# A change to a kernel

A Trainium2 kernel in raw Bass. Each change is traced through the code before it is run; then its result is given, and at the end why.

## The inputs

From the reference program:

~~~python
D_MODEL = 1024
BATCH = 1
SEQ = 256
DEPTH = 2
CHUNK = 64
Q_BLOCK = 128
D_FF = 2816
C_CONV = 512
CONV_WIDTH = 31
N_HEADS = 8
NOPE_DIM = 64
ROPE_DIM = 32
QK_DIM = NOPE_DIM + ROPE_DIM
V_DIM = 64
Q_LORA = 256
KV_LORA = 256
ROPE_THETA = 10000.0
EPS = 1e-6
D_IN = 2 * C_CONV + Q_LORA + KV_LORA + ROPE_DIM + 2 * D_MODEL
kernel_name = 'hybrid_conformer_mla_gated'
_drawn_inputs = setup_inputs
def setup_inputs(seed: int = 0) -> dict:
    key = jax.random.key(seed)
    ks = jax.random.split(key, 32)
    def nrm(k, shape, fan_in):
        return jax.random.normal(k, shape, jnp.float32) * fan_in ** -0.5
    def gain(k, shape):
        return 1.0 + 0.05 * jax.random.normal(k, shape, jnp.float32)
    def small(k, shape, s):
        return s * jax.random.normal(k, shape, jnp.float32)
    x = jax.random.normal(ks[0], (BATCH, SEQ, D_MODEL), jnp.float32)
    offset = jax.random.randint(ks[1], (BATCH, 1), 0, 1024, dtype=jnp.int32)
    positions = offset + jnp.arange(SEQ, dtype=jnp.int32)[None, :]
    return {
        'x': x,
        'positions': positions,
        'ffn1_norm': gain(ks[2], (DEPTH, D_MODEL)),
        'ffn1_w_gate': nrm(ks[3], (DEPTH, D_MODEL, D_FF), D_MODEL),
        'ffn1_w_up': nrm(ks[4], (DEPTH, D_MODEL, D_FF), D_MODEL),
        'ffn1_w_down': nrm(ks[5], (DEPTH, D_FF, D_MODEL), D_FF),
        'mix_norm': gain(ks[6], (DEPTH, D_MODEL)),
        'w_in': nrm(ks[7], (DEPTH, D_MODEL, D_IN), D_MODEL),
        'gate_bias': small(ks[8], (DEPTH, 2, D_MODEL), 0.1),
        'conv_w': nrm(ks[9], (DEPTH, CONV_WIDTH, C_CONV), CONV_WIDTH),
        'conv_b': small(ks[10], (DEPTH, C_CONV), 0.02),
        'conv_ln_g': gain(ks[11], (DEPTH, C_CONV)),
        'conv_ln_b': small(ks[12], (DEPTH, C_CONV), 0.02),
        'w_conv_out': nrm(ks[13], (DEPTH, C_CONV, D_MODEL), C_CONV),
        'cq_norm': gain(ks[14], (DEPTH, Q_LORA)),
        'ckv_norm': gain(ks[15], (DEPTH, KV_LORA)),
        'w_uq': nrm(ks[16], (DEPTH, Q_LORA, N_HEADS * QK_DIM), Q_LORA),
        'w_ukv': nrm(ks[17], (DEPTH, KV_LORA, N_HEADS * (NOPE_DIM + V_DIM)), KV_LORA),
        'q_norm': gain(ks[18], (DEPTH, QK_DIM)),
        'k_norm': gain(ks[19], (DEPTH, QK_DIM)),
        'w_mla_out': nrm(ks[20], (DEPTH, N_HEADS * V_DIM, D_MODEL), N_HEADS * V_DIM),
        'w_out': nrm(ks[21], (DEPTH, D_MODEL, D_MODEL), D_MODEL),
        'ffn2_norm': gain(ks[22], (DEPTH, D_MODEL)),
        'ffn2_w_gate': nrm(ks[23], (DEPTH, D_MODEL, D_FF), D_MODEL),
        'ffn2_w_up': nrm(ks[24], (DEPTH, D_MODEL, D_FF), D_MODEL),
        'ffn2_w_down': nrm(ks[25], (DEPTH, D_FF, D_MODEL), D_FF),
    }
def setup_inputs(seed=0):
    import zlib
    import numpy as np
    out = dict(_drawn_inputs(seed))
    spreads = {}
    factors = {'gate_bias': 3.198,
     'conv_b': 2.993,
     'conv_ln_b': 6.404,
     'cq_norm': 8.0,
     'ckv_norm': 7.192,
     'q_norm': 8.0,
     'k_norm': 8.0}
    for name, (base, spread) in spreads.items():
        noise = np.random.default_rng([zlib.crc32(name.encode()), seed]).standard_normal(out[name].shape)
        drawn = base * np.exp(spread * noise) if base else spread * noise
        out[name] = __import__('jax').numpy.asarray(drawn.astype(out[name].dtype))
    for name, factor in factors.items():
        out[name] = (out[name] * factor).astype(out[name].dtype)
    return out
~~~

## The kernel

This version passes the check below. Parts that the changes do not touch are left out, as marked.

~~~python
from contextlib import ExitStack
import numpy as np
import concourse.bass as bass
from concourse import mybir
ALU = mybir.AluOpType
ACT = mybir.ActivationFunctionType
AX = mybir.AxisListType
F32 = mybir.dt.float32
F32R = mybir.dt.float32r
BF16 = mybir.dt.bfloat16
I32 = mybir.dt.int32
U16 = mybir.dt.uint16
P = 128
DEPTH = 2
D = 1024
SEQ = 256
TT = SEQ // P
# ... lines 18 to 22 left out
CT = C // P
W = 31
H = 8
NOPE, ROPE, VD = 64, 32, 64
# ... lines 27 to 40 left out
U_FFN = 3 * NCH
# ... lines 42 to 44 left out
UM = U_FFN
assert U_LAYER % RING == 0 and U_LAYER % RAW == 0
M_PR, M_C01, M_UQ, M_UKV, M_C23, M_G, M_MLA, M_CO, M_WO = 0, 2, 4, 5, 6, 8, 16, 18, 20
# ... lines 48 to 78 left out
def trunk(nc, a):
    with ExitStack() as ctx:
        def sb(name, shape, dt=F32):
# ... lines 82 to 90 left out
        gThi = sb("gThi", [P, 4, SEQ], F32R)
        gTlo = sb("gTlo", [P, 4, SEQ], F32R)
# ... lines 93 to 96 left out
        vtok = sb("vtok", [P, TT, H, VD])
# ... lines 98 to 100 left out
        pT = sb("pT", [P, 2, 3 * P])
        bias = sb("bias", [P, C])
        mask = sb("mask", [P, SEQ])
        ident = sb("ident", [P, P])
        stats = sb("stats", [P, TT, 6])
# ... lines 106 to 138 left out
        prob = tail.rearrange("p (t k) -> p t k", t=TT)
        ctok = cu[:, :, W - 1:W - 1 + SEQ].rearrange("p (t a) n -> p t a n", t=TT)
        gain_rows = [cacc[0:DEPTH * KD, f, 0:P] for f in range(2)]
        bank = ctx.enter_context(nc.psum_tensor("bank", [P, 8, 512], F32))
# ... lines 143 to 183 left out
        acc_done = sem("acc_done")
# ... lines 185 to 211 left out
        qkt_ready = sem("qkt_ready")
        s_done = sem("s_done")
        max_ready = sem("max_ready")
# ... lines 215 to 217 left out
        pt_done = sem("pt_done")
        pt_ready = sem("pt_ready")
        pv_done = sem("pv_done")
        ot_hi = sem("ot_hi")
        ot_lo = sem("ot_lo")
        tap = sem("tap")
        conv_turned = sem("conv_turned")
        ln_stats = sem("ln_stats")
# ... lines 226 to 235 left out
        co_done = sem("co_done")
# ... lines 237 to 274 left out
        def _(sp):
# ... lines 276 to 279 left out
            def gate_up(l, f, c, c0, h):
                u0 = unit_gu(f, c0, h)
                dst = raw[:, slot(u0, RAW), 0:2048].rearrange("p (k g n) -> p k g n", k=4, g=2)
                rows = slice(4 * h * P, 4 * (h + 1) * P)
# ... lines 284 to 302 left out
            def first_quarter(u, q, landed):
                c, h = u // 2, u % 2
                dst = raw[:, slot(u, RAW), 0:2048].rearrange("p (k g n) -> p k g n", k=4, g=2)
                rows = slice((4 * h + 2 * q) * P, (4 * h + 2 * q + 2) * P)
                sp.wait_ge(wlo_ready, u + 1)
                for g, w in enumerate((wg[0], wu[0])):
                    sp.dma_start(dst[:, 2 * q:2 * q + 2, g, :],
                                 w[0, rows, c * FC:(c + 1) * FC].rearrange("(k p) n -> p k n", p=P)).then_inc(landed, 16)
# ... lines 311 to 377 left out
            for h in range(2):
                sp.wait_ge(last_new, h + 1)
                sp.dma_start(a["out"][0, P:SEQ, h * 512:(h + 1) * 512], x[:, 1, h * 512:(h + 1) * 512]).then_inc(stored, 16)
# ... lines 381 to 383 left out
        def _(pool):
            nc.gpsimd.memset(ident[:, :], 0.0).then_inc(const_ready, 1)
# ... lines 386 to 392 left out
            def norm(l, n):
                for t in range(TT):
                    pool.wait_ge(ms_ready, per_norm(l, n, t))
                    root(rs[:, t:t + 1], ms[:, t:t + 1]).then_inc(rs_ready, 1)
# ... lines 397 to 495 left out
        def _(pe):
# ... lines 497 to 504 left out
            def turn_factors(f):
                n = DEPTH * KD
                pe.wait_ge(fgain_landed[f], 16)
                nc.tensor.transpose(bank[:, f, 0:n], gain_rows[f], ident[0:n, 0:n]).then_inc(fgain_turned, 1)
            def hT(k, t=None):
# ... lines 510 to 515 left out
            def norm(l, n, t):
                if n == 1:
                    pe.wait_ge(h_ready, l * TT + t + 1)
                else:
                    pe.wait_ge(x_new, l * 6 + (n * TT + t + 1))
                for h in range(2):
                    if t:
                        pe.wait_ge(nlo, per_norm_half(l, n, 0, h))
                    for k in range(4):
                        o = (4 * h + k) * P
                        rows = htok[:, t * D + o:t * D + o + P] if n == 1 else x[:, t, o:o + P]
                        ins = nc.tensor.transpose(bank[:, 6 + h, k * P:(k + 1) * P], rows, ident[:, :])
                    ins.then_inc(ntr, 1)
            def ffn(l, f):
# ... lines 530 to 583 left out
                def first_gate_up():
                    for h in range(2):
                        for q in range(2):
# ... lines 587 to 590 left out
                            elif (h, q) == (0, 1):
                                first_turn(1, 1)
                                turn_factors(1)
                            elif (h, q) == (1, 1):
# ... lines 595 to 597 left out
                def second_gate_up(t):
                    for h in range(2):
                        for k in range(4):
                            if t == 0 and k == 0:
                                pe.wait_ge(first_lo, 3 + h)
                            elif t == 0 and k == 2:
                                unit_waits(pe, 0, 2 + h)
                            ins = products(gu_bank(1, t), hT(4 * h + k, t), wt(2 + h, 2048, 4, k, slice(0, 2 * FC)),
# ... lines 606 to 608 left out
                        elif h == 1:
                            ins.then_inc(gu_done, 1)
                def turn(c, t):
                    pe.wait_ge(gu_ready, per_ffn(l, f, c, t))
                    for k in range(2):
                        ins = nc.tensor.transpose(bank[:, 6 + t, k * P:(k + 1) * P], gu[:, t, k * P:(k + 1) * P],
                                                  ident[:, :])
                    ins.then_inc(gtr, 1)
                def down(c, c0, t, last=False, between=None):
# ... lines 618 to 623 left out
                    for k, m in order:
                        if between and (k, m) == (1, 0):
                            between()
# ... lines 627 to 634 left out
                    elif last:
                        ins.then_inc(acc_done, 1)
                def first():
# ... lines 638 to 644 left out
                    else:
                        gate_up(0, 0, 0, between=lambda: norm(l, n, 1))
# ... lines 647 to 654 left out
                def last():
                    c = NCH - 1
                    for t in range(TT):
# ... lines 658 to 661 left out
                        if t == 1 and (l, f) != (DEPTH - 1, 1):
                            pe.wait_ge(glo, per_ffn(l, f, c, 1))
                            norm(l + f, 1 - f, 0)
# ... lines 665 to 672 left out
            def latents_turn(l):
                for j in range(2):
                    pe.wait_ge(pr_norm, l + 1)
                    for k in range(2):
                        for t in range(TT):
                            o = (k * TT + t) * P
                            ins = nc.tensor.transpose(bank[:, 6 + j, o:o + P],
                                                      pr[:, t, (2 * j + k) * P:(2 * j + k + 1) * P], ident[:, :])
                    ins.then_inc(lat_tr, 1)
            def conv_in(l, j, base, b0, between=None):
                for g in range(2):
                    u = UM + base + g
                    unit_waits(pe, l, u)
                    for ct in range(2):
                        if between and (g, ct) == (1, 0):
                            between(l)
                        for k in range(KD):
                            ins = products(bank[:, b0 + g, ct * SEQ:(ct + 1) * SEQ],
                                           wt(u, 2048, KD, k, slice(ct * P, (ct + 1) * P)), hT(k),
                                           start=(k == 0), stop=(k == KD - 1))
                    ins.then_inc(unit_free, 1)
            def head_turn(l, h):
                if h == 0:
                    pe.wait_ge(pool_step, (l + 1) * N_ROT)
                    pe.wait_ge(qk_norm, l + 1)
                else:
                    pe.wait_ge(qkt_ready, l * (2 * H) + 2 * h)
                for j, tok in enumerate((qtok, ktok)):
                    for t in range(TT):
                        o = j * SEQ + t * P
                        ins = nc.tensor.transpose(bank[0:QK, 4, o:o + P], tok[:, t, h, :], ident[:, :])
                ins.then_inc(qkt_done, 1)
            def head_scores(l, h):
                pe.wait_ge(qkt_ready, l * (2 * H) + 2 * h + 2)
                if h:
                    pe.wait_ge(max_ready, l * (2 * H) + 2 * h)
                q = qkT[0:QK, h % 2, :]
                nc.tensor.matmul(bank[:, 5, 0:P], q[:, 0:P], q[:, SEQ:SEQ + P], start=True, stop=True)
                nc.tensor.matmul(bank[:, 5, P:3 * P], q[:, P:2 * P], q[:, SEQ:2 * SEQ], start=True,
# ... lines 712 to 741 stand in the diff
                                           start=(i == 0 and k == 0), stop=(i == units - 1 and k == 1))
                    if t == 1:
                        ins.then_inc(unit_free, 1)
                    elif i == units - 1:
                        ins.then_inc(done, 1)
            def conv_turn(l, t):
# ... lines 748 to 754 stand in the diff
                pe.wait_ge(ln_ready, (l + 1) * TT)
                for ct in range(CT):
                    for t in range(TT):
                        o = (ct % 2) * SEQ + t * P
                        ins = nc.tensor.transpose(bank[:, 6 + ct // 2, o:o + P],
                                                  ctok[:, t, ct // 2, (ct % 2) * P:(ct % 2 + 1) * P], ident[:, :])
                ins.then_inc(ln_turned, 1)
            def mixer(l):
                for t in range(TT):
                    for h in range(2):
                        u = UM + M_PR + h
# ... lines 766 to 768 left out
                        for k in range(4):
                            if (t, h, k) == (0, 1, 2):
                                norm(l, 1, 1)
                            for m in range(2):
                                ins = products(bank[:, 2 * t + m, 0:PR // 2], hT(4 * h + k, t),
# ... lines 774 to 777 left out
                        elif h == 1:
                            ins.then_inc(pr_done, 1)
                conv_in(l, 0, M_C01, 4, between=latents_turn)
                for t in range(TT):
                    if t == 0:
                        unit_waits(pe, l, UM + M_UQ)
                        pe.wait_ge(lat_lo, l * 4 + 2)
                        pe.wait_ge(pr_ready, (l + 1) * 2)
                    for k in range(2):
                        for b, c0, c1 in q_pieces(t):
                            ins = products(b, gT(k, t), wt(UM + M_UQ, 2 * H * QK, 2, k, slice(c0, c1)),
                                           start=(k == 0), stop=(k == 1))
                    ins.then_inc(unit_free if t else q_done, 1)
                for t in range(TT):
                    if t == 0:
                        unit_waits(pe, l, UM + M_UKV)
                        pe.wait_ge(lat_lo, l * 4 + 4)
                        pe.wait_ge(cu_ready, l * 2 + 1)
                    for k in range(2):
                        for m in range(2):
                            ins = products(bank[:, 3 + 2 * t + m, :], gT(2 + k, t),
                                           wt(UM + M_UKV, 2048, 2, k, slice(m * 512, (m + 1) * 512)),
# ... lines 800 to 803 left out
                for u8 in range(8):
                    g, kh = u8 // 2, u8 % 2
                    b0 = 2 if g % 2 == 0 else 0
# ... lines 807 to 817 stand in the diff
                            if g == 1:
                                pe.wait_ge(cu_ready, l * 2 + 2)
                            elif g > 1:
# ... lines 821 to 851 stand in the diff
                def y_turn(t):
                    for h in range(2):
                        pe.wait_ge(y_ready, l * 4 + t * 2 + h + 1)
                        for k in range(4):
                            o = (4 * h + k) * P
                            ins = nc.tensor.transpose(bank[:, 2 * t + h, k * P:(k + 1) * P], gates[:, t, o:o + P],
# ... lines 858 to 869 stand in the diff
            pe.wait_ge(const_ready, 4)
            turn_factors(0)
            keep_busy(1)
# ... lines 873 to 877 left out
        def _(act):
            def split(l, u0, turns=0):
# ... lines 880 to 882 left out
                nc.scalar.activation(whi[:, slot(u0, RING), 0:USED[u0]], raw[:, slot(u0, RAW), 0:USED[u0]],
                                     ACT.Copy).then_inc(whi_ready, 1)
# ... lines 885 to 891 left out
            def first_split(u, q):
# ... lines 893 to 898 left out
                nc.scalar.activation(whi[:, slot(u, RING), cols], raw[:, slot(u, RAW), cols],
                                     ACT.Copy).then_inc(whi_ready if q else first_hi, 1)
            def gained_round(l, n, t, h):
                act.wait_ge(ntr, per_norm_half(l, n, t, h))
                act.wait_ge(fgain_ready, n // 2 + 1)
                for k in range(4 * h, 4 * h + 4):
                    ins = nc.scalar.activation(hThi[:, k, t * P:(t + 1) * P],
                                               bank[:, norm_bank(l, n, t, h), (k - 4 * h) * P:(k - 4 * h + 1) * P],
                                               ACT.Copy,
# ... lines 908 to 911 left out
            def factors(f):
                act.wait_ge(fgain_turned, f + 1)
                nc.scalar.activation(fgain[:, f, :, :].rearrange("p l k -> p (l k)"), bank[:, f, 0:DEPTH * KD],
                                     ACT.Copy).then_inc(fgain_ready, 1)
# ... lines 916 to 921 left out
            def norm_round(l, n, t):
                for h in range(2):
                    act.wait_ge(ntr, per_norm_half(l, n, t, h))
                    nc.scalar.activation(hThi[:, 4 * h:4 * h + 4, t * P:(t + 1) * P],
                                         bank[:, 6 + h, :].rearrange("p (k n) -> p k n", k=4),
                                         ACT.Copy).then_inc(nhi, 1)
            def ffn(l, f):
# ... lines 929 to 937 left out
                def split_planes(c, t):
# ... lines 939 to 942 left out
                    nc.scalar.activation(planes[:, :, :, t, :], words, ACT.Copy).then_inc(planes_ready, 1)
                def round_joined(c, c0):
                    act.wait_ge(joined, per_turn(l, f, c) + 1)
                    if not (isinstance(c, int) and c < 2):
                        unit_released(act, l, c * 3 + UB[f])
                    nc.scalar.activation(gThi[:, (c0 % 2) * 2:(c0 % 2) * 2 + 2, :], g_turned.rearrange("p (k n) -> p k n", k=2),
                                         ACT.Copy).then_inc(ghi, 2)
                def round_gu(c, c0, t):
                    act.wait_ge(gtr, (l * 2 + f) * TT + t + 1)
                    nc.scalar.activation(gThi[:, (c0 % 2) * 2:(c0 % 2) * 2 + 2, t * P:(t + 1) * P],
                                         bank[:, 6 + t, 0:2 * P].rearrange("p (k n) -> p k n", k=2),
                                         ACT.Copy).then_inc(ghi, 1)
# ... lines 955 to 977 left out
                def pair(c, c0, i=0):
# ... lines 979 to 982 left out
                    round_joined(c - 1, c0 - 1)
# ... lines 984 to 990 left out
                    pair(i * 2 + 2, 2, i * 2)
                    pair(i * 2 + 3, 3, i * 2)
                c = NCH - 1
# ... lines 994 to 1001 stand in the diff
                if f == 0:
                    norm_squares(l, 1, 0)
                silu(c, 1)
# ... lines 1005 to 1007 left out
            def mixer(l):
                s = iter(range(UM + LEAD, UM + U_MIX + LEAD))
                def one():
                    split(l, next(s))
                def load_bias(g):
                    act.dma_start(bias[:, :], a["gate_bias"][l, g // 2:g // 2 + 1, (g % 2) * C:(g % 2 + 1) * C]
# ... lines 1014 to 1018 left out
                for t in range(TT):
                    if t == 0:
                        act.wait_ge(pr_done, l + 1)
                    else:
                        unit_released(act, l, UM + M_PR + 1)
                    nc.scalar.activation(krope[:, t, :], bank[:, 2 * t + 1, PR // 2 - ROPE:PR // 2], ACT.Copy)
                    nc.scalar.activation(pr[:, t, :].rearrange("p (m n) -> p m n", m=2),
                                         bank[:, 2 * t:2 * t + 2, 0:PR // 2], ACT.Copy).then_inc(pr_ready, 1)
# ... lines 1027 to 1030 left out
                one()
                one()
                act.wait_ge(vec_landed, (l + 1) * 48)
                for j in range(2):
                    act.wait_ge(lat_tr, l * 2 + j + 1)
                    for k in range(2):
                        nc.scalar.activation(gThi[:, 2 * j + k, :], bank[:, 6 + j, k * SEQ:(k + 1) * SEQ], ACT.Copy,
                                             scale=vec[:, V_CQ + 2 * j + k:V_CQ + 2 * j + k + 1]).then_inc(lat_hi, 1)
                one()
                unit_released(act, l, UM + M_C01 + 1)
                nc.scalar.activation(cacc[:, 0:2, :].rearrange("p c n -> p (c n)"), bank[:, 5, :], ACT.Tanh,
                                     scale=0.5).then_inc(tanh_ready, 1)
                one()
                for t in range(TT):
                    for b, c0, c1 in q_pieces(t):
                        if t == 0 and c0 == 0:
                            act.wait_ge(q_done, l + 1)
                        else:
                            unit_released(act, l, UM + M_UQ)
                        nc.scalar.activation(qtok[:, t, :, :].rearrange("p h d -> p (h d)")[:, c0:c1], b,
                                             ACT.Copy).then_inc(q_ready, 1)
# ... lines 1052 to 1054 left out
                for t in range(TT):
                    if t == 0:
                        act.wait_ge(kv_done, l + 1)
                    else:
                        unit_released(act, l, UM + M_UKV)
                    for m in range(2):
                        kv = bank[:, 3 + 2 * t + m, :].rearrange("p (h d) -> p h d", h=4)
                        nc.scalar.activation(ktok[:, t, 4 * m:4 * m + 4, 0:NOPE], kv[:, :, 0:NOPE],
                                             ACT.Copy).then_inc(kv_ready, 1)
                        nc.scalar.activation(vtok[:, t, 4 * m:4 * m + 4, :], kv[:, :, NOPE:NOPE + VD],
                                             ACT.Copy).then_inc(kv_ready, 1)
                    act.wait_ge(pool_step, l * N_ROT + 7)
                    nc.scalar.activation(ktok[:, t, 1:H, NOPE:QK],
                                         ktok[:, t, 0:1, NOPE:QK].to_broadcast([P, H - 1, ROPE]),
                                         ACT.Copy).then_inc(kr_ready, 1)
# ... lines 1070 to 1077 left out
                one()
                one()
                one()
                unit_released(act, l, UM + M_C23 + 1)
                nc.scalar.activation(cacc[:, 2:4, :].rearrange("p c n -> p (c n)"), bank[:, 1, :], ACT.Tanh,
                                     scale=0.5).then_inc(tanh_ready, 1)
                def head_copy(h):
                    act.wait_ge(qkt_done, l * H + h + 1)
                    for j in range(2):
                        nc.scalar.activation(qkT[0:QK, h % 2, j * SEQ:(j + 1) * SEQ],
                                             bank[0:QK, 4, j * SEQ:(j + 1) * SEQ], ACT.Copy,
                                             scale=vec[0:QK, V_QK + j:V_QK + j + 1]).then_inc(qkt_ready, 1)
                def head_exp(h):
                    act.wait_ge(max_ready, l * (2 * H) + 2 * h + 2)
                    nc.scalar.activation(prob[:, 0, 0:P], prob[:, 0, 0:P], ACT.Exp, bias=neg_max[:, 0:1], scale=-1.0,
                                         accum_out=psum_h[:, 0:1])
                    nc.scalar.activation(prob[:, 1, :], prob[:, 1, :], ACT.Exp, bias=neg_max[:, 1:2], scale=-1.0,
# ... lines 1095 to 1101 stand in the diff
                    nc.scalar.activation(prob[:, 1, :], prob[:, 1, :], ACT.Copy,
                                         scale=rsum[h % 2][:, 1:2]).then_inc(prob_ready, 1)
# ... lines 1104 to 1110 stand in the diff
                        o = gates[:, t, g * C:(g + 1) * C]
                        nc.scalar.activation(o, o, ACT.Tanh, scale=0.5).then_inc(gate_ready, 1)
                    if g < 3:
                        load_bias(g + 1)
                def load_tables(function, column):
# ... lines 1116 to 1139 stand in the diff
                load_tables(ACT.Silu, 89)
                act.wait_ge(ln_turned, l + 1)
                for h in range(2):
                    for ct in (2 * h, 2 * h + 1):
                        nc.scalar.activation(cacc[:, ct, :], bank[:, 6 + h, (ct % 2) * SEQ:(ct % 2 + 1) * SEQ], ACT.Silu,
                                             scale=vec[:, V_LG + ct:V_LG + ct + 1],
                                             bias=vec[:, V_LB + ct:V_LB + ct + 1]).then_inc(act_silu, 1)
                    act.wait_ge(act_silu, l * CT + 2 * h + 2)
                    nc.scalar.activation(hThi[:, 2 * h:2 * h + 2, :], cacc[:, 2 * h:2 * h + 2, :],
                                         ACT.Copy).then_inc(c_hi, 1)
                one()
                one()
                for t in range(TT):
                    for h in range(2):
                        act.wait_ge(yt_done, l * 4 + t * 2 + h + 1)
                        nc.scalar.activation(hThi[:, 4 * h:4 * h + 4, t * P:(t + 1) * P],
                                             bank[:, 2 * t + h, :].rearrange("p (k n) -> p k n", k=4),
                                             ACT.Copy).then_inc(yt_hi, 1)
                    if t == 0:
                        one()
                        one()
# ... lines 1161 to 1166 left out
            for l in range(DEPTH):
# ... lines 1168 to 1180 left out
                for u in range(UM + 2, UM + LEAD):
# ... lines 1182 to 1187 left out
        def _(dve):
# ... lines 1189 to 1194 left out
            def rest(out, in_, hi):
                return nc.vector.tensor_tensor(out, in_, hi.bitcast(F32), ALU.subtract)
# ... lines 1197 to 1207 left out
            def norm_rest(l, n, t):
                for h in range(2):
                    dve.wait_ge(nhi, per_norm_half(l, n, t, h))
                    rest(hTlo[:, 4 * h:4 * h + 4, t * P:(t + 1) * P],
# ... lines 1212 to 1238 left out
            def residual(l, stage, t, b0, u_last):
                if t == 0:
                    dve.wait_ge(acc_done, l * 3 + stage + 1)
# ... lines 1242 to 1246 left out
            def ffn(l, f):
                def mul(c, t):
                    dve.wait_ge(silu_ready, per_ffn(l, f, c, t))
                    if not (isinstance(c, int) and c == 0):
                        dve.wait_ge(planes_ready, (per_turn(l, f, c) - 2) * TT + t + 1)
                    if isinstance(c, int) and c == 0:
                        dve.wait_ge(rs_ready, per_norm(l, 2 * f, t))
                    nc.vector.scalar_tensor_tensor(out=gu[:, t, :], in0=gu_bank(c, t)[:, FC:2 * FC],
                                                   scalar=rs[:, t:t + 1], in1=sgate[:, t, :], op0=ALU.mult,
                                                   op1=ALU.mult).then_inc(gu_ready, 1)
                def rest_gu(c, c0, t):
                    dve.wait_ge(ghi, per_ffn(l, f, c, t))
                    o = gThi[:, (c0 % 2) * 2:(c0 % 2) * 2 + 2, t * P:(t + 1) * P]
                    rest(gTlo[:, (c0 % 2) * 2:(c0 % 2) * 2 + 2, t * P:(t + 1) * P],
# ... lines 1261 to 1265 left out
                def rest_joined(c, c0):
                    dve.wait_ge(ghi, per_ffn(l, f, c, 1))
                    o = slice((c0 % 2) * 2, (c0 % 2) * 2 + 2)
                    rest(gTlo[:, o, :], g_turned.rearrange("p (k n) -> p k n", k=2), gThi[:, o, :]).then_inc(glo, 2)
                def pair(c, c0, i=0):
                    u = UB[f] + 2 + 3 * c0
                    split(l, u, i)
                    mul(c, 0)
# ... lines 1274 to 1276 left out
                    mul(c, 1)
                    split(l, u + 2, i)
                if (l, f) == (0, 0):
# ... lines 1280 to 1284 left out
                    mul(0, 0)
                else:
                    split(l, UB[f] + 2)
                    mul(0, 0)
                    norm_scale(l, 2 * f, 1)
                    split(l, UB[f] + 3)
                mul(0, 1)
                split(l, UB[f] + 4)
                pair(1, 1)
                with dve.Fori(0, (NCH - 3) // 2) as i:
                    pair(i * 2 + 2, 2, i * 2)
                    pair(i * 2 + 3, 3, i * 2)
                c = NCH - 1
# ... lines 1298 to 1306 stand in the diff
                residual(l, 2 * f, 0, 0, UB[f] + U_FFN - 1)
                if f == 0:
                    norm_scale(l, 1, 0)
                    norm_apply(l, 1, 0)
                mul(c, 1)
# ... lines 1312 to 1314 left out
            def mixer(l):
                s = iter(range(UM + LEAD, UM + U_MIX + LEAD))
                done = [0]
                seen = {}
                def one():
                    split(l, next(s))
                def conv(ct, k):
                    half = ct % 2
                    if half in seen:
                        dve.wait_ge(tap, l * N_TAP + seen[half])
                    o = bank[:, 7, half * SEQ:(half + 1) * SEQ]
                    if k == W:
                        ins = nc.vector.tensor_scalar(cacc[:, ct, :], o, 0.5, vec[:, V_CB + ct:V_CB + ct + 1], ALU.mult,
                                                      ALU.add)
                    else:
                        i = cu[:, ct, k:k + SEQ]
                        w = vec[:, V_W + ct * W + k:V_W + ct * W + k + 1]
# ... lines 1332 to 1339 left out
                work = {ct: [(ct, k) for k in range(W + 1)] for ct in range(CT)}
                turn = [0]
                def taps(n):
                    for _ in range(n):
                        now = [w for ct, w in work.items() if w and ct // 2 < len(ready)][:2]
                        if now:
                            conv(*now[turn[0] % len(now)].pop(0))
                            turn[0] += 1
                ready = []
                def conv_gate(j, b0):
                    dve.wait_ge(tanh_ready, l * 2 + j + 1)
                    nc.vector.scalar_tensor_tensor(out=cu[:, 2 * j:2 * j + 2, W - 1:W - 1 + SEQ],
# ... lines 1352 to 1362 left out
                one()
                dve.wait_ge(vec_landed, (l + 1) * 48)
                for j in range(2):
                    dve.wait_ge(lat_hi, l * 4 + 2 * j + 2)
                    for k in range(2):
                        nc.vector.scalar_tensor_tensor(out=gTlo[:, 2 * j + k, :],
                                                       in0=bank[:, 6 + j, k * SEQ:(k + 1) * SEQ],
                                                       scalar=vec[:, V_CQ + 2 * j + k:V_CQ + 2 * j + k + 1],
                                                       in1=gThi[:, 2 * j + k, :].bitcast(F32), op0=ALU.mult,
                                                       op1=ALU.subtract).then_inc(lat_lo, 1)
                one()
                one()
                conv_gate(0, 4)
                dve.wait_ge(lat_lo, (l + 1) * 4)
                one()
                taps(EARLY_TAPS[0])
# ... lines 1379 to 1386 left out
                taps(EARLY_TAPS[1])
                sums(1)
                taps(EARLY_TAPS[2])
# ... lines 1390 to 1394 left out
                one()
# ... lines 1396 to 1399 left out
                def head_max(h):
                    dve.wait_ge(s_done, l * H + h + 1)
                    if h:
                        dve.wait_ge(pt_done, l * H + h)
                    if h == 0:
                        dve.wait_ge(qscale_ready, l + 1)
                    nc.vector.memset(small[:, 94:95], 0.0)
                    nc.vector.tensor_tensor_reduce(out=prob[:, 0, 0:P], in0=bank[:, 5, 0:P], in1=mask[:, P:2 * P],
                                                   scale=neg_qscale[:, h:h + 1], scalar=3e38, op0=ALU.add,
                                                   op1=ALU.min, accum_out=neg_max[:, 0:1]).then_inc(max_ready, 1)
                    nc.vector.tensor_tensor_reduce(out=prob[:, 1, :], in0=bank[:, 5, P:3 * P], in1=mask[:, :],
                                                   scale=neg_qscale[:, H + h:H + h + 1], scalar=3e38, op0=ALU.add,
                                                   op1=ALU.min, accum_out=neg_max[:, 1:2]).then_inc(max_ready, 1)
                def head_sum(h):
                    dve.wait_ge(exp_ready, l * H + h + 1)
                    nc.vector.reciprocal(rsum[h % 2], psum_h).then_inc(rsum_ready, 1)
# ... lines 1416 to 1422 stand in the diff
                            dve.wait_ge(gate_done, l * 4 + g + 1)
                            dve.wait_ge(bias_landed, l * 64 + 16 * (g + 1))
                        else:
# ... lines 1426 to 1453 stand in the diff
                dve.wait_ge(ln_moments, (l + 1) * TT)
                nc.vector.tensor_scalar(ms, moments[:, :, 1], EPS, None, ALU.add).then_inc(lnv_ready, 1)
                gate_bias(3)
                assert done[0] == N_TAP
                def gated(t, half, b0, ready_sem):
                    o = gates[:, t, half * D:(half + 1) * D]
                    nc.vector.scalar_tensor_tensor(out=o, in0=o, scalar=1.0,
                                                   in1=bank[:, b0:b0 + 2, :].rearrange("p b n -> p (b n)"),
# ... lines 1462 to 1468 stand in the diff
                dve.wait_ge(mla_done, l + 1)
                gated(0, 1, 2, ym_ready)
                for h in range(2):
                    dve.wait_ge(c_hi, l * 2 + h + 1)
                    rest(hTlo[:, 2 * h:2 * h + 2, :], cacc[:, 2 * h:2 * h + 2, :],
                         hThi[:, 2 * h:2 * h + 2, :]).then_inc(c_lo, 1)
                nc.vector.memset(small[:, 90:91], 0.0).then_inc(vec_used, 1)
                unit_released(dve, l, UM + M_MLA + 1)
                gated(1, 1, 0, ym_ready)
                assert next(s) == POOL_LATE
                for t in range(TT):
                    if t == 0:
                        dve.wait_ge(co_done, l + 1)
                    else:
                        unit_released(dve, l, UM + M_CO + 1)
# ... lines 1484 to 1492 left out
                    one()
                    for h in range(2):
                        dve.wait_ge(yt_hi, l * 4 + t * 2 + h + 1)
                        rest(hTlo[:, 4 * h:4 * h + 4, t * P:(t + 1) * P],
                             bank[:, 2 * t + h, :].rearrange("p (k n) -> p k n", k=4),
                             hThi[:, 4 * h:4 * h + 4, t * P:(t + 1) * P]).then_inc(yt_lo, 1)
                    if t == 0:
                        one()
                        one()
# ... lines 1502 to 1511 left out
            for l in range(DEPTH):
# ... lines 1513 to 1534 left out
                for u in range(UM + 2, UM + LEAD):
                    split(l, u)
                mixer(l)
                residual(l, 1, 0, 4, UM + U_MIX - 1)
                rest_of(2, 0)
                residual(l, 1, 1, 2, UM + U_MIX - 1)
# ... lines 1541 to 1551 left out
_BIG = ["x", "positions", "ffn1_norm", "ffn1_w_gate", "ffn1_w_up", "ffn1_w_down", "mix_norm", "w_in", "gate_bias",
        "w_conv_out", "w_uq", "w_ukv", "q_norm", "k_norm", "w_mla_out", "w_out", "ffn2_norm", "ffn2_w_gate",
        "ffn2_w_up", "ffn2_w_down"]
def kernel(**inputs):
# ... lines 1556 to 1560 left out
    taps = np.asarray(inputs["conv_w"]).reshape(DEPTH, W, CT, P).transpose(0, 3, 2, 1).reshape(DEPTH, P, CT * W)
    ones = np.ones((DEPTH, P - NOPE), np.float32)
    qk = [np.concatenate([np.asarray(inputs[n])[:, :NOPE], ones], axis=1) for n in ("q_norm", "k_norm")]
    arrays["vec"] = np.ascontiguousarray(np.concatenate(
        [taps] + [tiles(np.asarray(inputs[n])) for n in ("conv_b", "conv_ln_g", "conv_ln_b", "cq_norm", "ckv_norm")]
# ... lines 1566 to 1570 left out
    args["out"] = nc.dram_tensor("out", (1, SEQ, D), F32, kind="ExternalOutput").ap()
# ... lines 1572 to 1574 left out
~~~

## The check

Each version is built for the chip and then run in the instruction-level simulator with its race detector on. The run must end, and the outputs must be finite and agree with the reference within bounds. A version can fail by a data race, a semaphore race, a deadlock, NaN or inf, wrong values, a read of memory that it has not written, or a refusal by the build. The simulator fills memory that was never written with NaN and refuses most reads of bytes that still belong to an earlier tile.

## Change 1, to the kernel above

~~~diff
--- before.py
+++ after.py
@@ -712,30 +712,28 @@
                                  stop=True).then_inc(s_done, 1)
             def head_probs(l, h):
                 pe.wait_ge(prob_ready, l * H + h + 1)
-                pe.wait_ge(qkt_ready, l * (2 * H) + min(2 * h + 4, 2 * H))
                 if h:
                     pe.wait_ge(pt_ready, l * H + h)
-                nc.tensor.transpose(bank[:, 4, 0:P], prob[:, 0, 0:P], ident[:, :])
-                nc.tensor.transpose(bank[:, 4, P:2 * P], prob[:, 1, 0:P], ident[:, :])
-                nc.tensor.transpose(bank[:, 4, 2 * P:3 * P], prob[:, 1, P:2 * P], ident[:, :]).then_inc(pt_done, 1)
+                nc.tensor.transpose(bank[:, 6, 0:P], prob[:, 0, 0:P], ident[:, :])
+                nc.tensor.transpose(bank[:, 6, P:2 * P], prob[:, 1, 0:P], ident[:, :])
+                nc.tensor.transpose(bank[:, 6, 2 * P:3 * P], prob[:, 1, P:2 * P], ident[:, :]).then_inc(pt_done, 1)
             def head_values(l, h):
                 pe.wait_ge(pt_ready, l * H + h + 1)
                 if h:
                     pe.wait_ge(ot_lo, l * H + h)
                 p = pT[:, h % 2, :]
-                n = (h % 2 + 1) * VD
-                v = vtok[:, :, h - h % 2:h + 1, :].rearrange("p t h d -> p t (h d)")
-                nc.tensor.matmul(bank[0:n, 6, 0:2 * P], v[:, 0, :], p[:, 0:2 * P], start=True, stop=False,
-                                 skip_group_check=True)
-                nc.tensor.matmul(bank[0:n, 6, P:2 * P], v[:, 1, :], p[:, 2 * P:3 * P], start=False, stop=True,
-                                 skip_group_check=True).then_inc(pv_done, 1)
+                v = vtok[:, :, h - h % 2:h - h % 2 + 2, :].rearrange("p t h d -> p t (h d)")
+                nc.tensor.matmul(bank[:, 5, 3 * P:4 * P], v[:, 0, :], p[:, 0:P], start=True, stop=True)
+                nc.tensor.matmul(bank[:, 6, 3 * P:4 * P], v[:, 0, :], p[:, P:2 * P], start=True, stop=False)
+                nc.tensor.matmul(bank[:, 6, 3 * P:4 * P], v[:, 1, :], p[:, 2 * P:3 * P], start=False,
+                                 stop=True).then_inc(pv_done, 1)
             def rows_out(l, u, units, lhs, t, b0, done, between={}):
                 for i in range(units):
-                    if i in between:
-                        between[i]()
                     if t == 0:
                         unit_waits(pe, l, u + i)
                     for k in range(2):
+                        if 2 * i + k in between:
+                            between[2 * i + k]()
                         for m in range(2):
                             ins = products(bank[:, b0 + m, :], lhs(2 * i + k, t),
                                            wt(u + i, 2048, 2, k, slice(m * 512, (m + 1) * 512)),
@@ -748,7 +746,7 @@
                 if t == 0:
                     pe.wait_ge(tap, (l + 1) * N_TAP)
                 for ct in range(CT):
-                    ins = nc.tensor.transpose(bank[:, 7 - 2 * t, ct * P:(ct + 1) * P],
+                    ins = nc.tensor.transpose(bank[:, 7 - 3 * t, ct * P:(ct + 1) * P],
                                               cacc[:, ct, t * P:(t + 1) * P], ident[:, :])
                 ins.then_inc(conv_turned, 1)
             def ln_turn(l):
@@ -807,11 +805,11 @@
                     u = UM + M_G + u8
                     if u8 == 0:
                         pe.wait_ge(kv_ready, l * 8 + 8)
-                    else:
-                        head_turn(l, u8)
                     for t in range(TT):
-                        if u8 == 0 and t == 1:
+                        if (u8, t) == (0, 1):
                             head_turn(l, 0)
+                        if (u8, t) == (H - 1, 1):
+                            head_values(l, H - 3)
                         if t == 0:
                             unit_waits(pe, l, u)
                         if kh == 0:
@@ -821,31 +819,35 @@
                                 pe.wait_ge(gate_sum, l * 8 + ((g - 2) * 2 + t + 1))
                         for k in range(4):
                             if (u8, t, k) == (H - 1, 1, 2):
-                                head_values(l, H - 2)
+                                pe.wait_ge(ot_lo, l * H + H - 2)
+                                head_probs(l, H - 2)
+                                head_scores(l, H - 1)
                             ins = products(bank[:, b0 + t, :], hT(4 * kh + k, t), wt(u, 2048, 4, k, slice(0, 512)),
                                            start=(kh == 0 and k == 0), stop=(kh == 1 and k == 3))
                         if t == 1:
                             ins.then_inc(unit_free, 1)
                         elif kh == 1:
                             ins.then_inc(gate_done, 1)
-                        if t == 0 and u8:
+                    if u8 < H - 1:
+                        if u8 > 1:
+                            head_values(l, u8 - 2)
+                        if u8:
                             head_probs(l, u8 - 1)
-                            head_scores(l, u8)
-                        if t == 1:
-                            if u8 == 0:
-                                head_scores(l, 0)
-                            elif u8 < H - 1:
-                                head_values(l, u8 - 1)
-                head_probs(l, H - 1)
+                        head_scores(l, u8)
+                        head_turn(l, u8 + 1)
                 for t in range(TT):
                     conv_turn(l, t)
-                head_values(l, H - 1)
-                def out_half(h):
-                    pe.wait_ge(ot_lo, l * H + 4 * h + 4)
+                head_values(l, H - 2)
+                head_probs(l, H - 1)
+                def outputs(n):
+                    pe.wait_ge(ot_lo, l * H + n)
+                def last_values():
+                    head_values(l, H - 1)
+                    outputs(H - 2)
                 for t in range(TT):
                     pe.wait_ge(gate_sum, l * 8 + (6 if t == 0 else 8))
                     rows_out(l, UM + M_MLA, 2, gT, t, 2 - 2 * t, mla_done,
-                             between={0: lambda: out_half(0), 1: lambda: out_half(1)} if t == 0 else
+                             between={0: lambda: outputs(4), 2: last_values, 3: lambda: outputs(H)} if t == 0 else
                              {0: lambda: ln_turn(l)})
                 def conv_half(h):
                     pe.wait_ge(c_lo, l * 2 + h + 1)
@@ -858,12 +860,12 @@
                                                       ident[:, :])
                         ins.then_inc(yt_done, 1)
                 rows_out(l, UM + M_CO, 2, hT, 0, 4, co_done,
-                         between={0: lambda: conv_half(0), 1: lambda: conv_half(1)})
-                rows_out(l, UM + M_CO, 2, hT, 1, 6, co_done, between={1: lambda: y_turn(0)})
+                         between={0: lambda: conv_half(0), 2: lambda: conv_half(1)})
+                rows_out(l, UM + M_CO, 2, hT, 1, 6, co_done, between={2: lambda: y_turn(0)})
                 pe.wait_ge(yt_lo, l * 4 + 2)
-                rows_out(l, UM + M_WO, 4, hT, 0, 4, acc_done, between={3: lambda: y_turn(1)})
+                rows_out(l, UM + M_WO, 4, hT, 0, 4, acc_done, between={6: lambda: y_turn(1)})
                 pe.wait_ge(yt_lo, l * 4 + 4)
-                rows_out(l, UM + M_WO, 4, hT, 1, 2, acc_done, between={3: lambda: norm(l, 2, 0)})
+                rows_out(l, UM + M_WO, 4, hT, 1, 2, acc_done, between={6: lambda: norm(l, 2, 0)})
             pe.sem_inc(unit_free, RING)
             pe.wait_ge(dve_const, 1)
             keep_busy(4)
@@ -994,8 +996,8 @@
                 final = (l, f) == (DEPTH - 1, 1)
                 after = (l, UB[f] + U_FFN) if f == 0 else (l + 1, 0)
                 split(l, UB[f] + U_FFN - 1)
+                round_joined(c - 1, c - 1)
                 silu(c, 0)
-                round_joined(c - 1, c - 1)
                 round_gu(c, c, 0)
                 if not final:
                     split(*after)
@@ -1095,7 +1097,7 @@
                                          accum_out=psum_h[:, 1:2]).then_inc(exp_ready, 1)
                 def head_probs(h):
                     act.wait_ge(pt_done, l * H + h + 1)
-                    nc.scalar.activation(pT[:, h % 2, :], bank[:, 4, 0:3 * P], ACT.Copy).then_inc(pt_ready, 1)
+                    nc.scalar.activation(pT[:, h % 2, :], bank[:, 6, 0:3 * P], ACT.Copy).then_inc(pt_ready, 1)
                 def head_scale(h):
                     act.wait_ge(rsum_ready, l * H + h + 1)
                     nc.scalar.activation(prob[:, 0, 0:P], prob[:, 0, 0:P], ACT.Copy, scale=rsum[h % 2][:, 0:1])
@@ -1104,7 +1106,8 @@
                 def head_hi(h):
                     act.wait_ge(pv_done, l * H + h + 1)
                     rows = slice(h % 2 * VD, (h % 2 + 1) * VD)
-                    nc.scalar.activation(gThi[rows, h // 2, :], bank[rows, 6, 0:SEQ], ACT.Copy).then_inc(ot_hi, 1)
+                    nc.scalar.activation(gThi[rows, h // 2, :].rearrange("p (t n) -> p t n", t=TT),
+                                         bank[rows, 5:7, 3 * P:4 * P], ACT.Copy).then_inc(ot_hi, 1)
                 def gate_tanh(g):
                     for t in range(TT):
                         act.wait_ge(gate_sum, l * 8 + (g * 2 + t + 1))
@@ -1116,24 +1119,32 @@
                     nc.scalar.activation(small[:, column:column + 1], expo[:, :], function)
                 load_tables(ACT.Exp, 88)
                 head_copy(0)
-                for u8 in range(1, 8):
-                    if u8 == 1:
-                        head_exp(0)
-                        head_scale(0)
-                    head_copy(u8)
-                    if u8 > 1:
-                        head_hi(u8 - 2)
-                    one()
-                    head_probs(u8 - 1)
-                    if u8 % 2 == 0:
-                        gate_tanh(u8 // 2 - 1)
-                    head_exp(u8)
-                    if u8 in (3, 5):
+                for h in range(H - 1):
+                    if h:
+                        head_probs(h - 1)
+                    head_copy(h + 1)
+                    if h == H - 2:
+                        act.wait_ge(max_ready, l * (2 * H) + 2 * h + 2)
+                        head_hi(h - 2)
+                        head_exp(h)
+                        head_scale(h)
+                        head_hi(h - 1)
                         one()
-                    if u8 == H - 1:
-                        head_hi(u8 - 1)
-                    head_scale(u8)
+                    else:
+                        head_exp(h)
+                        if h > 1:
+                            head_hi(h - 2)
+                        one()
+                        head_scale(h)
+                    if h % 2:
+                        gate_tanh(h // 2)
+                    elif h in (2, 4):
+                        one()
+                head_probs(H - 2)
+                head_exp(H - 1)
+                head_scale(H - 1)
                 head_probs(H - 1)
+                head_hi(H - 2)
                 head_hi(H - 1)
                 gate_tanh(3)
                 one()
@@ -1298,9 +1309,9 @@
                 final = (l, f) == (DEPTH - 1, 1)
                 after = (l, UB[f] + U_FFN) if f == 0 else (l + 1, 0)
                 split(l, UB[f] + U_FFN - 1)
-                mul(c, 0)
                 join(c - 1)
                 rest_joined(c - 1, c - 1)
+                mul(c, 0)
                 rest_gu(c, c, 0)
                 if not final:
                     split(*after)
@@ -1416,7 +1427,8 @@
                 def head_rest(h):
                     dve.wait_ge(ot_hi, l * H + h + 1)
                     rows = slice(h % 2 * VD, (h % 2 + 1) * VD)
-                    rest(gTlo[rows, h // 2, :], bank[rows, 6, 0:SEQ], gThi[rows, h // 2, :]).then_inc(ot_lo, 1)
+                    rest(gTlo[rows, h // 2, :].rearrange("p (t n) -> p t n", t=TT), bank[rows, 5:7, 3 * P:4 * P],
+                         gThi[rows, h // 2, :].rearrange("p (t n) -> p t n", t=TT)).then_inc(ot_lo, 1)
                 def gate_bias(g):
                     for t in range(TT):
                         if t == 0:
@@ -1426,28 +1438,33 @@
                             unit_released(dve, l, UM + M_G + 2 * g + 1)
                         nc.vector.tensor_tensor(gates[:, t, g * C:(g + 1) * C], bank[:, (2 if g % 2 == 0 else 0) + t, :],
                                                 bias[:, :], ALU.add).then_inc(gate_sum, 1)
+                taps(8)
+                for h in range(H - 2):
+                    head_max(h)
+                    taps(3)
+                    head_sum(h)
+                    if h > 1:
+                        head_rest(h - 2)
+                    if h % 2:
+                        gate_bias(h // 2)
+                    taps(10)
+                head_max(H - 2)
+                taps(1)
+                head_rest(H - 4)
+                taps(2)
+                head_sum(H - 2)
+                taps(2)
+                head_rest(H - 3)
                 taps(4)
-                head_max(0)
-                taps(2)
-                head_sum(0)
-                for u8 in range(1, 8):
-                    taps(4)
-                    if u8 > 1:
-                        head_rest(u8 - 2)
-                    taps(3)
-                    if u8 % 2 == 0:
-                        gate_bias(u8 // 2 - 1)
-                    head_max(u8)
-                    taps(3 if u8 == H - 1 else 4)
-                    head_sum(u8)
-                    if u8 < H - 1:
-                        taps(3)
-                head_rest(H - 2)
+                head_max(H - 1)
+                taps(3)
+                head_sum(H - 1)
                 taps(CT * W)
                 for t in range(TT):
                     dve.wait_ge(conv_turned, l * TT + t + 1)
-                    nc.vector.bn_stats(out=stats[:, t, :], in_=bank[:, 7 - 2 * t, :]).then_inc(ln_stats, 1)
-                head_rest(H - 1)
+                    nc.vector.bn_stats(out=stats[:, t, :], in_=bank[:, 7 - 3 * t, :]).then_inc(ln_stats, 1)
+                for h in (H - 2, H - 1):
+                    head_rest(h)
                 for t in range(TT):
                     dve.wait_ge(ln_stats, l * TT + t + 1)
                     nc.vector.bn_aggr(out=moments[:, t, :], in_=stats[:, t, :]).then_inc(ln_moments, 1)
@@ -1462,7 +1479,7 @@
                                                    op0=ALU.add, op1=ALU.mult).then_inc(ready_sem, 1)
                 dve.wait_ge(lnr_ready, l + 1)
                 for t in range(TT):
-                    nc.vector.tensor_scalar(ctok[:, t, :, :], bank[:, 7 - 2 * t, :].rearrange("p (a n) -> p a n", a=2),
+                    nc.vector.tensor_scalar(ctok[:, t, :, :], bank[:, 7 - 3 * t, :].rearrange("p (a n) -> p a n", a=2),
                                             moments[:, t, 0:1], rs[:, t:t + 1], ALU.subtract,
                                             ALU.mult).then_inc(ln_ready, 1)
                 dve.wait_ge(gate_ready, (l + 1) * 8)
~~~

### Trace

**Step 1. Hunks in diff order.**
- PE `head_probs`: transposes move from bank 4 to bank 6 columns 0:384, and the `qkt_ready` wait goes.
- PE `head_values`: writes 128 rows to bank 5 and bank 6, columns 384:512. It was n rows of bank 6, columns 0:256.
- `rows_out`: `between` is keyed by 2i+k and runs after `unit_waits`.
- `conv_turn(1)`, `bn_stats`, `ctok`: bank 5 becomes bank 4.
- PE gate loop: turns, probs, scores and values are reordered, and values lag by two heads.
- MLA, CO and WO `between` keys are rewritten.
- ACT and DVE `ffn` tails: join and round move before `silu(c, 0)` and `mul(c, 0)`.
- ACT `head_probs`, `head_hi` and head loop; DVE `head_rest` and head loop.

**Step 2. Is the new value product right?** `v[:, 0, :]` with `p[:, 0:P]` gives query tile 0 into bank 5. `v[:, 0, :]` with `p[:, P:2*P]`, plus `v[:, 1, :]` with `p[:, 2*P:3*P]`, gives tile 1 into bank 6. This is the old causal split.
The pair slice `h - h % 2` to `+2` has two heads, so M = 128, all of it written by the kv copies before `kv_ready` reaches 8. `head_hi` reads `bank[rows, 5:7, 3 * P:4 * P]` as [64, 2, 128], matching `(t n)`.
The start in bank 6 clears the whole bank's bits. The transposes there have nothing accumulating, and the two accumulating matmuls are adjacent. Values are sound.

**Step 3. Deadlock in the head pipeline?** PE order:
- u8=0: scores 0, turn 1.
- u8=1: probs 0, scores 1, turn 2.
- u8=2: values 0, probs 1, scores 2, turn 3.
- u8=6: values 4, probs 5, scores 6, turn 7.
- u8=7: values 5, then `ot_lo` 6, probs 6, scores 7; later values 6, probs 7, values 7.

At u8=6, values 4 needs `ot_lo` 4, which is rest 3 in DVE trip 5. That needs hi 3 in ACT trip 5, hence values 3 at u8=5.
At u8=7, values 5 needs rest 4. DVE issues it after max 6, and ACT's hi 4 waits only for that max. Rest 5 follows sum 6, and ACT issues hi 5 after scale 6. Probs 6 then has `prob_ready` 7.
The tail has hi 6 after ACT probs 7, whose transposes follow values 6; values 7 waits for rest 6. The order closes without a cycle.

**Step 4. Gate and split counts.** ACT had seven `one()` plus two at u8 3 and 5; now seven plus two at h 2 and 4. `head_copy(h + 1)` still follows the freeing of unit h. `gate_bias(2)` runs at h=5, so the `gate_sum` 6 wait is met. `taps(CT * W)` still drains the remainder, and the final assert counts `N_TAP`.

**Step 5. `between` keys.** MLA key 2 comes before gT(2), with `ot_lo` 6; key 3 comes before gT(3), with `ot_lo` 8. CO key 2 is i=1 and WO key 6 is i=3, as before. `unit_waits` now precedes the callback, so unit 17 must be split before values 7. ACT has issued at least sixteen visible `one()` calls by then; `LEAD` is left out, but `range(UM + 2, UM + LEAD)` suggests it exceeds 2. No cycle shows.

**Step 6. SBUF reuse.** pT[h%2] is rewritten by ACT probs h after `pt_done` for h, which follows values h-2 on PE. Skill pages state that matmuls complete in order. qkT[(h+1)%2] is rewritten after turn h+1, which follows scores h and h-1. Both hold. `prob` is rewritten by max h only after `pt_done` h.

**Step 7. FFN tail.** `join(c - 1)` uses chunk c-1, whose multiplications and planes belong to the preceding `pair`, so it needs nothing from `silu(c, 0)`. `round_joined` waits for `joined` and an older unit. The body of `join` is left out; the printed lines show no cycle.

**Step 8. Bank sharing in 5 and 6.** The Trainium skill's PSUM page says two engines may not touch one bank and quadrant at once, even at disjoint columns. Bank 5 now holds scores in 0:384 and values in 384:512, so values h must be ordered against DVE `head_max(h+1)`, which reads bank 5.
For h ≥ 1, `if h: pe.wait_ge(ot_lo, l * H + h)` waits for rest h-1. DVE issues that in trip h+1 after `head_max(h + 1)`, and its queue is strict FIFO. Values 1 is therefore after max 2, and values 4 after max 5. Values 5 waits for rest 4, after max 6. Values 6 follows `conv_turn`, whose `tap` wait follows max 7.
Probs h+1 and scores h+2 follow values h directly, while hi h waits behind max h+2, hence scores h+2. At u8=7 that does not hold, and the printed `ot_lo` 6 wait covers it.

**Step 9. The case h = 0.** Values 0 skips the `ot_lo` wait. What orders it after `head_max(1)`? Its own wait is `pt_ready` 1, from ACT `head_probs(0)`, issued before `head_exp(1)` and so before any wait on max 1. Earlier on PE, scores 1 waits for `max_ready` 2, which is max 0 only. `head_turn(2)` waits for `qkt_ready` 4, which is copy 1. Gate u8=2 waits for `cu_ready`, from the conv gate before the heads, and for its weight unit.
`head_max(1)` itself waits for `s_done` 2 and `pt_done` 1, neither of which follows values 0. So DVE's read of bank 5, columns 0:384, and PE's write of columns 384:512 have no semaphore between them, in each layer. Bytes are disjoint; the bank and quadrants are the same. In time, eight `products` calls at u8=2 separate them, so actual overlap needs a late DVE. `unit_waits` is left out, but DVE's new head loop contains no split that could carry the order.

**Step 10. Does bank sharing matter to this code?** ACT's q copy makes its second t=0 piece wait for `unit_released`, and the new `ot_lo` wait at u8=7 guards only disjoint columns. Both read as bank-level guards.

**Step 11. Other banks.** `conv_turn(1)` into bank 4 follows scores 7's `qkt_ready` wait for copy 7. `ln_turn` into bank 6 follows `ot_lo` 8. CO into banks 4 and 5 follows `c_lo`.

**Step 12. Weighing.** Values, progress and SBUF reuse hold on the printed lines. One gap remains: `head_values(l, 0)` against `head_max(1)` on bank 5. It is likely to be reported if bank conflicts are judged by ordering, and likely to be missed if only overlap in time counts. The forecast leans slightly to a race.

Verdict before the run: it fails with a data race (chance of passing: 45 in 100).

### Result

The version failed with a data race.

~~~text
PsumBankConflict: PSUM bank conflict (core 0): PE WRITE(bank) and the earlier DVE READ(bank) both use PSUM bank 5, partitions 0-31, and nothing orders them: the earlier instruction is DVE instruction #195 and engine PE is only synchronized with DVE instructions through #181.
Prior Instruction I-7489 : DVE TENSOR_TENSOR_REDUCE_ADD_MIN out=[dt.float32@htok_set+1792:[[2048, 128], [1, 256]], dt.float32@small_set+81:[[160, 128], [1, 1]]] in=[dt.float32@bank_set+2688:[[4096, 128], [1, 256]], dt.float32@mask_set:[[256, 128], [1, 256]], 300000000000000000000000000000000000000, dt.float32@small_set+23:[[160, 128], [1, 1]]] isa_opcode=174 verify=True op_name=TENSOR_TENSOR_REDUCE_ADD_MIN rd1_en=True subdim=0 shape=CustomDveShape.TTSS imm2=0.0 row=2 perf_max=0 stateful=False 
Current Instruction I-2326 :  PE Matmult wait:S[pt_ready]>=1 out=[dt.float32@bank_set+2944:[[4096, 128], [1, 128]]] in=[dt.float32@pT_set:[[768, 128], [1, 128]], dt.float32@vtok_set:[[1024, 128], [1, 128]]] start_tensor_calc=True stop_tensor_calc=True tile_size=(128, 128) tile_position=(0, 0) 
~~~

## Trying a fix

Step 9 found this fault. The PE Matmult that waits for `pt_ready` 1 is `head_values(0, 0)`, writing bank 5 from column 384 (2944 = 5*512+384). DVE #195 is the second read of `head_max(1)`, from column 128 (2688); PE knows DVE through #181. The repair must supply that missing order for `h == 0`.

~~~diff
--- before.py
+++ after.py
@@ -722,4 +722,6 @@
                 if h:
                     pe.wait_ge(ot_lo, l * H + h)
+                else:
+                    pe.wait_ge(max_ready, l * (2 * H) + 4)
                 p = pT[:, h % 2, :]
                 v = vtok[:, :, h - h % 2:h - h % 2 + 2, :].rearrange("p t h d -> p t (h d)")
~~~

Two increments per head make count 4 in each layer the end of `head_max(1)`. Its own needs, scores 1 and probs 0, precede values 0 on PE, so no cycle arises. The increments of `head_max(2)` need scores 2, behind the new wait, so the count is safe. Later values have `ot_lo` or the `tap` wait. The remaining risk is a fault hidden behind this one, likely in the reordered FFN tails or left-out lines. Chance of passing: 84 in 100.

The patched version passed the check.

The passing run confirms that the pair is now ordered and that no further fault shows in the check; the patched version was not run on a chip. The wait is a true ordering and a cure. It gives up only the freedom of values 0 to overlap `head_max(1)`: scores 2 already asked for the same `max_ready` count. No other printed place needs mending. The FFN tail hunks were not tested alone.

## Why change 1 failed

The Trainium skill's PSUM page gives the rule: TensorE writing and VectorE reading one bank and quadrant at once raises `PSUM_COLLISION`, even at disjoint columns. The check asks that a semaphore order such a pair. Before the change, scores used bank 5 and values bank 6, so separate banks protected them. On a chip the harm comes if the two overlap in time (not run).

The trace in hindsight. The forecast was right, by the true cause. Step 9 decided it, and its counts hold: `pt_ready` 1, `s_done` 2, `pt_done` 1 and `max_ready` 2.

Step 3 is false in one clause: "ACT's hi 4 waits only for that max". `head_hi` also waits for `pv_done`, 5 at l = 0, from values 4; the order still closes.

The result settles step 12's doubt, "if bank conflicts are judged by ordering": they are, and eight `products` calls between do not count. It also shows that the left-out `unit_waits` carried no such order. Step 5 (`LEAD`), step 7 (`join`) and step 10 (`unit_released`) leaned on left-out lines. The failing run named no second fault, and the patched version passed.

To carry over. When a change moves a PE result into a PSUM bank and quadrant that another engine still reads or writes, check every trip for a semaphore wait ordering the two even at disjoint columns, above all the first trip where `if h:` skips a wait.
